# A change to a kernel

A Trainium2 kernel in raw Bass. Each change is traced through the code before it is run; then its result is given, and at the end why.

## The inputs

From the reference program:

~~~python
D_MODEL = 1024
BATCH = 1
SEQ = 512
DEPTH = 2
N_MIXERS = 2
N_A_LAYERS = (DEPTH + 1) // 2
N_B_LAYERS = DEPTH // 2
HEAD_DIM = 64
ATTN_SCALE = HEAD_DIM ** -0.5
A_DILATED = ((128, 1), (512, 4), (2048, 16))
A_N_GROUPS = 3
A_HEADS_PER_GROUP = D_MODEL // HEAD_DIM
A_HEADS = A_N_GROUPS * A_HEADS_PER_GROUP
A_GROUP_WIDTH = A_HEADS_PER_GROUP * HEAD_DIM
A_IN_COLS = A_N_GROUPS * 3 * A_GROUP_WIDTH
B_HEADS = D_MODEL // HEAD_DIM
B_WIDTH = B_HEADS * HEAD_DIM
B_IN_COLS = 3 * B_WIDTH + B_HEADS
Q_BLOCK = 128
REL_BUCKETS = 32
REL_MAX_DIST = 2048
N_GROUPS = 4
EXPERTS_PER_GROUP = 4
N_EXPERTS = N_GROUPS * EXPERTS_PER_GROUP
EXPERT_FF = D_MODEL // 4
TOP_K_IN_GROUP = 2
EPS = 1e-6
NEG_INF = -1e30
DEPTH_2 = 1
SSM_WIDTH = D_MODEL // 2
SSM_GROUP_SIZE = 16
SSM_GROUPS = SSM_WIDTH // SSM_GROUP_SIZE
SSM_STATE = 64
DT_MIN = 1e-3
DT_MAX = 1e-1
POOL_WIDTH = D_MODEL // 2
POOL_WINDOWS = (2, 4, 8, 16)
POOL_GROUPS = len(POOL_WINDOWS)
_drawn_inputs = setup_inputs
def setup_inputs(seed=0):
    out = dict(first_inputs(seed))
    for name, value in second_inputs(seed + 1).items():
        if name != "x":
            out[name + "_2"] = value
    return out
def setup_inputs(seed=0):
    import zlib
    import numpy as np
    out = dict(_drawn_inputs(seed))
    spreads = {}
    factors = {'norm_mix': 8.0,
     'norm_ffn': 4.099,
     'rel_bias': 4.679,
     'a_q_norm': 8.0,
     'a_k_norm': 8.0,
     'b_f_bias': 8.0,
     'b_q_norm': 8.0,
     'b_k_norm': 8.0,
     'router_group_b': 8.0,
     'router_expert_b': 8.0,
     'b_in_2': 40.01,
     'ssm_log_dt_2': 46.904,
     'ssm_lam_re_2': 64.0,
     'ssm_lam_im_2': 44.152,
     'ssm_b_re_2': 62.744,
     'ssm_b_im_2': 64.0,
     'ssm_c_re_2': 62.552,
     'ssm_c_im_2': 63.672,
     'ssm_b_glu_2': 64.0,
     'norm_g_2': 8.0,
     'ssm_d_2': 2.771,
     'ssm_w_glu_2': 7.877,
     'pool_scale_2': 8.0}
    for name, (base, spread) in spreads.items():
        noise = np.random.default_rng([zlib.crc32(name.encode()), seed]).standard_normal(out[name].shape)
        drawn = base * np.exp(spread * noise) if base else spread * noise
        out[name] = __import__('jax').numpy.asarray(drawn.astype(out[name].dtype))
    for name, factor in factors.items():
        out[name] = (out[name] * factor).astype(out[name].dtype)
    return out
~~~

## The kernel

This version passes the check below. Parts that the changes do not touch are left out, as marked.

~~~python
from contextlib import ExitStack
import numpy as np
import concourse.bass as bass
from concourse import mybir
F32 = mybir.dt.float32
F32R = mybir.dt.float32r
ALU = mybir.AluOpType
ACT = mybir.ActivationFunctionType
AX = mybir.AxisListType.X
P = 128
SEQ = 512
D = 1024
KT = D // P
TB = SEQ // P
HD = 64
HEADS = D // HD
PAIRS = HEADS // 2
GROUPS = 3
DILATION = (1, 4, 16)
N_EXP = 16
EPG = 4
FF = D // 4
EPS = 1e-6
NEG = -1.0e30
UNIT = KT * P
SLOTS = 6
SPLITS = 3
ARENA = 23616
DIAG = (384, 256, 64)
DIAG_AT = (0, 384, 640)
SSM_W = 512
SG = 32
SC = 16
SP_ = 64
# ... lines 35 to 41 stand in the diff
    at = 0
    for name, width in (("norm_mix", 16), ("norm_ffn", 16), ("c", 8), ("b_ada", 96), ("gains", 4),
                        ("f_bias", 1), ("norm_g", 8), ("b_in", 32), ("lam_re", ST), ("lam_im", ST),
                        ("log_dt", ST), ("ssm_d", 4), ("b_glu", 4), ("pool_scale", 4),
                        ("final_g", 8)):
        COLS[name] = (at, at + width)
        at += width
    return at
N_COLS = _columns()
def weight_order():
    order = [("w_ada0", n) for n in range(16)]
    ada = [("w_ada0", n) for n in range(16, 48)] + [("w_ada1", n) for n in range(48)]
    for f in range(PAIRS):
        for g in range(GROUPS):
            for c in range(3):
                order.append(("w_in0", (g * 3 + c) * PAIRS + f))
                order += [ada.pop(0) for _ in range(min(len(ada), ADA_AFTER[g][c]))]
    assert not ada
    order += [("w_out0", n) for n in range(KT)]
    def moe(layer):
        def expert(e):
            return [(f"w_{x}{layer}", 2 * e + n) for n in range(2) for x in ("gate", "up")]
        found = []
        for e in range(N_EXP):
            found += expert(e)
            if e % EPG == 0 and e:
                found += [(f"w_down{layer}", KT * (e // EPG - 1) + n) for n in range(KT)]
        return found + [(f"w_down{layer}", KT * 3 + n) for n in range(KT)]
    order += moe(0)
    order += [("w_in1", c * PAIRS + f) for f in range(PAIRS) for c in range(3)]
    order += [("w_out1", n) for n in range(KT)]
    order += moe(1)
    order += [("w_in2", n) for n in (*range(8), *range(12, 16), *range(8, 12), *range(16, 26))]
    order += [("w_glu", n) for n in range(2)]
    order += [("w_in2", n) for n in range(26, 32)]
    order += [(name, n) for n in range(4) for name in ("w_branch_a", "w_branch_b")]
    return order + [("w_out2", n) for n in range(KT)]
class Lane:
    def __init__(self, sem):
        self.sem, self.count, self.steps, self.reached = sem, 0, [], {}
    def wait(self, marks):
        for mark in marks:
            if mark is None:
                continue
            sem, value = mark
            if self.reached.get(sem.name, 0) < value:
                self.reached[sem.name] = value
                self.steps.append((None, (sem, value), {}, None))
    def do(self, instruction, *args, after=(), signal=True, **kw):
        self.wait(after)
        if not signal:
            self.steps.append((instruction, args, kw, None))
            return None
        self.count += 1
        self.steps.append((instruction, args, kw, (self.sem, 1)))
        return (self.sem, self.count)
    def last(self):
        return (self.sem, self.count) if self.count else None
    def play(self, engine):
        for instruction, args, kw, inc in self.steps:
            if instruction is None:
                engine.wait_ge(args[0], args[1])
            elif inc is None:
                instruction(*args, **kw)
            else:
                instruction(*args, **kw).then_inc(*inc)
class Rotation:
    def __init__(self, tiles):
        self.tiles, self.users, self.n = tiles, [[] for _ in tiles], -1
    def take(self):
        self.n += 1
        i = self.n % len(self.tiles)
        users, self.users[i] = self.users[i], []
        return i, self.tiles[i], users
    def used(self, i, *marks):
        self.users[i] += marks
def build(nc, a, out):
    ctx = ExitStack()
    with ctx:
        def sb(name, shape, dt=F32):
# ... lines 122 to 124 left out
        bank = [ctx.enter_context(nc.psum_tensor(f"bank{i}", [P, 512], F32)) for i in range(8)]
        pe, act, dve, pool = (Lane(sem(f"{n}_done")) for n in ("pe", "act", "dve", "pool"))
        sp = Lane(sem("sp_unused"))
        V, S, T, G = nc.vector, nc.scalar, nc.tensor, nc.gpsimd
        dma_count = {}
        def dma(lane, engine, dst, src, s, after=()):
            lane.wait(after)
            dma_count[s.name] = dma_count.get(s.name, 0) + 16
            lane.steps.append((engine.dma_start, (dst, src), {}, (s, 16)))
            return (s, dma_count[s.name])
        def everything():
            return [lane.last() for lane in (pe, act, dve, pool)]
# ... lines 137 to 140 left out
        mul, add, sub = ALU.mult, ALU.add, ALU.subtract
# ... lines 142 to 158 left out
        stat_m = sb("stat_m", [P, GROUPS, HEADS, TB])
        stat_n = sb("stat_n", [P, GROUPS, HEADS, TB])
        stat_d = sb("stat_d", [P, GROUPS, HEADS, TB])
# ... lines 162 to 165 left out
        arena = sb("arena", [P, ARENA])
# ... lines 167 to 174 left out
        def cut(at, shape):
            n = int(np.prod(shape))
            assert at + n <= ARENA, (at, n)
# ... lines 178 to 188 left out
        for dst, src in ((ident, "ident"), (halves, "halves")):
            const_in = dma(pool, G, dst[:, :], a[src], s_const)
# ... lines 191 to 197 left out
        def load_next():
            assert len(loaded) < SLOTS or len(loaded) - SLOTS in consumed
# ... lines 200 to 228 left out
        def next_unit(name, unit):
            n = used_n[0]
            assert order[n] == (name, unit), (order[n], name, unit)
# ... lines 232 to 243 left out
        class Unit:
# ... lines 245 to 253 left out
            def times(self, o, moving, after=(), cols=range(KT), first=True, last=True, final=True):
                pe.wait([self.ready, *after])
                steps = []
                for n, k in enumerate(cols):
                    high, low, mark = moving(n)
                    pe.wait([mark])
                    for q, (w, m) in enumerate(((self.low, high), (self.high, low), (self.high, high))):
                        start = first and n == 0 and q == 0
                        stop = last and n == len(cols) - 1 and q == 2
# ... lines 263 to 269 left out
        def halve(value, high, low, after, dst_free=(), engine=None):
# ... lines 271 to 277 left out
        e3 = dve.do(V.reciprocal, ada_in[:, :], ada_in[:, :], after=[e2])
# ... lines 279 to 285 left out
        def ada_unit(layer, unit, banks, products=ada_prod, multiplier=(pool, G)):
            n = next_unit(f"w_ada{layer}", unit)
            while len(loaded) <= n:
                load_next()
            while len(splits) <= n:
                splits.append(None)
                split_n[0] = len(splits)
            i, tile, arrived = loaded[n]
            pi, prod, pu = products.take()
            lane, e = multiplier
            m = lane.do(e.tensor_tensor, prod.rearrange("p (k n) -> p k n", n=P),
                        tile.rearrange("p (k n) -> p k n", n=P),
                        ada_in[:, :].unsqueeze(2).broadcast_to([P, KT, P]), mul,
                        after=[arrived, ada_ready, *pu])
            slots.used(i, m)
            consumed.add(n)
            si, part, su = ada_sum.take()
            m = dve.do(V.tensor_reduce, part[:, :], prod.rearrange("p (k n) -> p n k", n=P), AX, add,
                       after=[m, *su])
            products.used(pi, m)
            ada_pending.append((layer, unit, banks, si, part, m))
        ada_pending = []
        def ada_finish(keep=0):
# ... lines 309 to 312 left out
            for n, (layer, unit, banks, si, part, m) in enumerate(todo):
                done = matmuls([(b[:, n:n + 1], part[:, :], ones[:, 0:1], True, True)], [m, ones_set, *users])
                ada_sum.used(si, done)
            for n, (layer, unit, banks, si, part, m) in enumerate(todo):
# ... lines 317 to 327 left out
        class Norm:
# ... lines 329 to 343 left out
            def scale(self):
                ln_and_exp()
                self.sum_up()
                assert self.n == KT
# ... lines 348 to 385 left out
        mixed = cut(8704, [PAIRS, SEQ])
        bias2 = Rotation([cut(12800 + 1024 * i, [2, SEQ]) for i in range(2)])
        O = cut(14848, [2, GROUPS, SEQ])
        m_rows = cut(17920, [GROUPS, SEQ])
        d_rows = cut(19456, [GROUPS, SEQ])
# ... lines 391 to 406 left out
        class Projector:
# ... lines 408 to 411 left out
            def half(self, c, n):
                if n == 0:
                    self.unit = Unit(f"w_in{self.layer}", (self.g * 3 + c) * PAIRS + self.f)
# ... lines 415 to 446 left out
        tr_banks = Rotation([bank[5], bank[6]])
        out_free, o_free, rows_free, mixed_done = [], [[], []], [], []
        def attention(layer, g, f, side, proj):
# ... lines 450 to 457 left out
            if layer == 0:
                ti, bias_tile, bias_in_ = pair_bias[f]
                if g == 1 and f + 1 < PAIRS:
                    load_bias(f + 1)
            def v_turn():
                i, b, users = tr_banks.take()
# ... lines 464 to 466 left out
                tr_banks.used(i, mark)
                v_in.append(mark)
            def bias_of(hh, i, k0, w):
# ... lines 470 to 476 left out
                m = pool.do(G.tensor_scalar, tile[:, 0:w], table[:, 2 * f + hh, 0:w],
                            cq[:, i, 2 * f + hh:2 * f + hh + 1], None, add,
                            after=[*users, head_rows[2 * f + hh], cq_ready[0]])
                m = pool.do(G.affine_select, out=tile[:, w - P:w], in_=tile[:, w - P:w],
# ... lines 481 to 484 left out
            def logits(c, hh):
                rows = slice(HD * hh, HD * hh + HD)
                bi, b, users = logit_banks[hh].take()
                at, steps, places = 0, [], []
                for i, k0, w in chunks[c]:
                    steps.append((b[:, at:at + w], buf[rows, 0, P * i:P * i + P],
                                  buf[rows, 1, k0:k0 + w], True, True))
# ... lines 492 to 496 left out
                for i, k0, w, at in places:
                    bias, marks = bias_of(hh, i, k0, w)
                    if layer:
                        bias, j = bias
                    biased = dve.do(V.tensor_tensor_reduce, out=pt[:, at:at + w], in0=b[:, at:at + w],
                                    in1=bias, scale=1.0, scalar=-3.0e38, op0=add, op1=ALU.max,
                                    accum_out=stat_m[:, g, hx, i:i + 1], after=[done, *pusers, *marks])
                    if layer:
                        btile.used(j, biased)
                    elif g == GROUPS - 1:
                        bias2.used(ti, biased)
                logit_banks[hh].used(bi, biased)
                i0, n = places[0][0], len(places)
                cells[c, hh] = [pi, pt, places, dve.do(V.tensor_scalar, stat_n[:, g, hx, i0:i0 + n],
                                 stat_m[:, g, hx, i0:i0 + n], -1.0, None, mul, after=[biased])]
            def powers(c, hh):
                pi, pt, places, negated = cells[c, hh]
                hx = 2 * f + hh
                for i, k0, w, at in places:
                    powed = act.do(S.activation, pt[:, at:at + w], pt[:, at:at + w], ACT.Exp,
                                   bias=stat_n[:, g, hx, i:i + 1],
                                   accum_out=stat_d[:, g, hx, i:i + 1], after=[negated])
                cells[c, hh] = [pi, pt, places, powed]
                stats_done[0] = powed
            def turn(c, hh):
                pi, pt, places, powed = cells[c, hh]
                squares = [(i, k0 + s, at + s) for i, k0, w, at in places for s in range(0, w, P)]
                bi, b, users = tr_banks.take()
                done = transposes([(b[:, P * n:P * n + P], pt[:, at:at + P])
                                   for n, (i, k, at) in enumerate(squares)], [powed, *users])
                prob.used(pi, done)
                ti, tt, tusers = probT.take()
                w = P * len(squares)
                if hh:
                    copied = act.do(S.activation, tt[:, 0:w], b[:, 0:w], ACT.Copy, after=[done, *tusers])
                else:
                    copied = dve.do(V.tensor_copy, tt[:, 0:w], b[:, 0:w], after=[done, *tusers])
                tr_banks.used(bi, copied)
                cells[c, hh] = [ti, tt, squares, copied]
            def values(c, hh):
                ti, tt, squares, copied = cells[c, hh]
                rows = slice(HD * hh, HD * hh + HD)
                steps = []
                for n, (i, k, at) in enumerate(squares):
                    mine = [m for m, s in enumerate(squares) if s[0] == i]
                    steps.append((bank[7][rows, P * i:P * i + P],
                                  buf[:, 3, P * (k // P) + HD * hh:P * (k // P) + HD * hh + HD],
                                  tt[:, P * n:P * n + P], n == mine[0], n == mine[-1]))
                done = matmuls(steps, [copied, *v_in, *out_free])
                probT.used(ti, done)
                if c == len(chunks) - 1 and hh == 1:
                    o = O[:, f % 2, g, :] if layer == 0 else mixed[:, f, :]
                    mark = dve.do(V.tensor_copy, grouped(o, g), straight(bank[7][:, :], g),
                                  after=[done, *(o_free[f % 2] if layer == 0 and g == 0 else [])])
                    out_free[:] = [mark]
                    qk_free[side][:] = [done]
                    o_done[g] = mark
            def widen(src):
                vi, v, vu = vals.take()
                wide = dve.do(V.tensor_copy, v[:, :].rearrange("p (t h n) -> p t h n", t=TB, h=2),
                              src[:, g, 2 * f:2 * f + 2, :].rearrange("p h t -> p t h").unsqueeze(3)
                              .broadcast_to([P, TB, 2, HD]), after=[stats_done[0], *vu])
                return vi, v, wide
            def spread(widened, dst):
                vi, v, wide = widened
                i, b, users = tr_banks.take()
                done = matmuls([(b[:, P * t:P * t + P], v[:, P * t:P * t + P], ident[:, :], True, True)
                                for t in range(TB)], [wide, *users])
                vals.used(vi, done)
                if dst is None:
                    return i, b, done
                m = act.do(S.activation, grouped(dst, g), straight(b[:, :], g), ACT.Copy,
                           after=[done, *rows_free])
                tr_banks.used(i, m)
                return m
            widened = []
            def widen_all():
                if layer == 1:
                    d = stat_d[:, g, 2 * f:2 * f + 2, :]
                    stats_done[0] = dve.do(V.reciprocal, d, d, after=stats_done)
                widened.extend(widen(src) for src in ((stat_m, stat_d) if layer == 0 else (stat_d,)))
            def rows():
                if layer == 0:
                    row_marks.append(spread(widened[0], m_rows[:, g, :]))
                    row_marks.append(spread(widened[1], d_rows[:, g, :]))
                    return
                i, b, done = spread(widened[0], None)
                m = dve.do(V.tensor_tensor, mixed[:, f, :], mixed[:, f, :], b[:, :], mul,
                           after=[done, o_done[0]])
                tr_banks.used(i, m)
                mixed_done.append(m)
            def merge():
                if layer == 1 or g < GROUPS - 1:
                    return
                marks, row_marks[:] = list(row_marks), []
                top, part = merge_tmp[:, 0, :], merge_tmp[:, 1, :]
                def step(*args, after=()):
                    return dve.do(V.tensor_tensor, *args, after=[dve.last(), *after])
                step(top, m_rows[:, 0, :], m_rows[:, 1, :], ALU.max, after=[*marks, *rows_free])
                step(top, top, m_rows[:, 2, :], ALU.max)
                for j in range(GROUPS):
                    m = step(m_rows[:, j, :], m_rows[:, j, :], top, sub)
                def exponentials():
                    for j in range(GROUPS):
# ... lines 601 to 619 stand in the diff
                    o_free[f % 2] = [m]
                    mixed_done.append(m)
                o_marks = dict(o_done)
                deferred.append(exponentials)
            stages = [[] for _ in range(6)]
            n = len(chunks)
            gap = 1 if n == 3 else 2
            for at in range(6):
                for c, step in ((at - gap - 1, values), (at - gap, turn), (at - 1, powers), (at, logits)):
                    if 0 <= c < n:
                        for hh in range(2):
                            if step is powers and gap == 1:
                                continue
                            stages[at].append(lambda c=c, hh=hh, step=step: step(c, hh))
                            if step is logits and gap == 1:
                                stages[at].append(lambda c=c, hh=hh: powers(c, hh))
            stages[1 if gap == 2 else 0].append(v_turn)
            stages[n + 1].insert(0, widen_all)
            stages[n + 2].append(rows)
            stages[n + 2].append(merge)
            return stages
        proj_banks = Rotation([bank[0], bank[1]])
        o_done, stats_done, row_marks, pair_bias, deferred = {}, [None], [], {}, []
        cq_ready, head_rows = [None], {}
        def attend(layer, todo, h_in, extra):
            ln_and_exp()
            stages = []
            for n, (g, f) in enumerate([*todo, (None, None)]):
                if g is None:
                    mixed_in = []
                    ada_finish()
                    def mixed_halves(pairs):
                        for k in pairs:
                            m = halve(mixed[:, k, :], h_high[:, k, :], h_low[:, k, :],
                                      [mixed_done[k], projected])
                            mixed_in.append((h_high[:, k, :], h_low[:, k, :], m))
                    started = []
                    def start_unit(n, part):
                        if part == 0:
                            started.append((Unit(f"w_out{layer}", n, 2 - n), *proj_banks.take()))
                        unit, bi, b, users = started[n]
                        cols_ = range(4) if part == 0 else range(4, KT - 1)
                        unit.times(b[:, :], lambda k: mixed_in[cols_[k]], users, cols_, part == 0,
                                   False, False)
                    projected = pe.last()
                    mixed_halves(range(PAIRS - 1))
                    for n, stage in enumerate(stages):
                        for step in stage:
                            step()
                        if n < 4:
                            start_unit(n // 2, n % 2)
                    while deferred:
                        deferred.pop(0)()
                    mixed_halves([PAIRS - 1])
                    mixed_done.clear()
                    return lambda k: mixed_in[k], started
                proj = Projector(layer, g, f, n % 2, proj_banks, h_in)
                for c in range(3):
                    proj.half(c, 0)
                    if stages:
                        for step in stages.pop(0):
                            step()
                    for finish in proj.pending:
                        finish()
                    proj.pending = []
                    proj.half(c, 1)
                    extra(n, c)
                    if deferred:
                        deferred.pop(0)()
                    if stages:
                        for step in stages.pop(0):
                            step()
                assert not stages
                for finish in proj.pending:
                    finish()
                stages = attention(layer, g, f, n % 2, proj)
        def project_out(name, x_gate, src, banks, started=()):
            sums = Norm()
            for n in range(KT):
                if n < len(started):
                    unit, i, b, users = started[n]
                    done = unit.times(b[:, :], lambda k: src(KT - 1), [], [KT - 1], first=False)
                else:
                    i, b, users = banks.take()
                    done = linear(name, n, src, b[:, :], users)
                if x_gate is None:
                    m = dve.do(V.tensor_tensor, x[:, n, :], x[:, n, :], b[:, :], add, after=[done])
                else:
                    m = dve.do(V.scalar_tensor_tensor, x[:, n, :], b[:, :], x_gate(n), x[:, n, :], mul,
                               add, after=[done])
                if n >= len(started):
                    banks.used(i, m)
                sums.feed(n, m)
            return sums
        but2 = [bank[i] for i in (0, 1, 3, 4, 5, 6, 7)]
        but01 = [bank[i] for i in (3, 4, 5, 6, 7)]
        onehot = cut(8704, [704])[0:32, :]
        masked = cut(8704 + 704, [704])[0:16, :]
        rel = cut(8704 + 1408, [48])[0:32, :]
        diag = cut(8704 + 1472, [704])[0:16, :]
        for dst, src in ((onehot, "onehot"), (masked, "masked"), (rel, "rel_bias")):
            bias_in = dma(pool, G, dst, a[src], s_bias)
        for tile in bias2.tiles:
            cleared = pool.do(G.memset, tile[:, :, 384:512], NEG)
        diag_dram = a["diag_scratch"]
        flat = diag_dram.tensor
        def load_bias(f):
            def diagonals(at, rows, width):
                return bass.AP(flat, at + 2 * f * 704, [[1, rows], [704, 2], [1, width]])
            ti, tile, after = bias2.take()
            dma(act, S, tile[:, :, 0:256], diagonals(DIAG_AT[0], P, 256), s_table, [stored, cleared, *after])
            m = dma(act, S, tile[:, :, 256:384], diagonals(DIAG_AT[1], P, P), s_table)
            for q in range(4):
                m = dma(act, S, tile[32 * q:32 * q + 32, :, 480 - 32 * q:512 - 32 * q],
                        diagonals(DIAG_AT[2], 32, 32), s_table)
            pair_bias[f] = (ti, tile, m)
        s_table = sem("bias_tile_loaded")
        sums = Norm()
        for n in range(16):
            ada_unit(0, n, proj_banks, first_prod, (pool, G) if n % 3 == 0 else (dve, V))
            if n >= KT:
                sums.feed(n - KT, x_in)
            mod_ready = ada_finish(0 if n == 15 else 1) or None
        for g in range(GROUPS):
            w = slice(DIAG_AT[g], DIAG_AT[g] + DIAG[g])
            done = matmuls([(bank[3 + g][0:16, 0:DIAG[g]], rel[:, 16 * g:16 * g + 16], onehot[:, w],
                             True, True)], [bias_in])
            diag_done = dve.do(V.tensor_tensor, diag[:, w], bank[3 + g][0:16, 0:DIAG[g]], masked[:, w],
                               add, after=[done, bias_in])
        stored = dma(pool, G, diag_dram, diag, s_bias, [diag_done])
        h_in = modulated(0, 0, "norm_mix", sums, [mod_ready])
        load_bias(0)
        ada_left = [(0, n) for n in range(16, 48)] + [(1, n) for n in range(48)]
# ... lines 753 to 759 stand in the diff
        w_router_high = sb("w_router_high", [P, KT, 20], F32R)
        w_router_low = sb("w_router_low", [P, KT, 20], F32R)
        moe_done = []
        def moe(layer, sums, beside=lambda turn_, banks: None):
            at = 0
            router_w = cut(at, [KT, 20])
            router_b = cut(at + 160, [20])
            first = cut(at + 180, [4])
            lg = cut(at + 192, [TB, 20])
            small = {n: cut(at + 272 + 16 * i, [TB, 4]) for i, n in enumerate(
                ("ge", "oh", "es", "oh1", "oh2", "tmp"))}
            one = {n: cut(at + 400 + 4 * i, [TB]) for i, n in enumerate(
                ("gmax", "gsum", "gw", "best", "m1", "m2", "w1", "w2"))}
            quad = cut(at + 448, [TB, 4, 4])
            gates = cut(at + 512, [TB, N_EXP])
            gate_t = cut(at + 576, [SEQ])[0:16, :]
            router_rows = cut(at + 1088, [SEQ])[0:20, :]
            silu = Rotation([cut(at + 1600 + 512 * i, [SEQ]) for i in range(5)])
            s_router = sem(f"router{layer}_loaded")
            for dst, src in ((router_w, a[f"w_router{layer}"]), (router_b, a[f"b_router{layer}"]),
                             (first, a["first"])):
                router_in = dma(pool, G, dst, src, s_router, attended)
            h_in = modulated(layer, 1, "norm_ffn", sums, [router_in])
            rh = act.do(S.activation, w_router_high[:, :, :], router_w, ACT.Copy, after=[router_in])
            rl = dve.do(V.tensor_tensor, w_router_low[:, :, :], router_w,
                        w_router_high[:, :, :].bitcast(F32), sub, after=[rh])
            def router_logits():
                pe.wait([rl])
                for k in range(KT):
                    high, low, mark = h_in[k]
                    pe.wait([mark])
                    for q, (w, m) in enumerate(((w_router_low, high), (w_router_high, low),
                                                (w_router_high, high))):
                        done = pe.do(T.matmul, bank[3][0:20, :], w[:, k, :], m, start=k == 0 and q == 0,
                                     stop=k == KT - 1 and q == 2, signal=k == KT - 1 and q == 2)
                return act.do(S.activation, router_rows, bank[3][0:20, :], ACT.Copy, after=[done])
            def b3(v, n=4):
                return v.unsqueeze(2).broadcast_to([P, TB, n])
            def d(fn, *args, after=(), **kw):
                return dve.do(fn, *args, after=[dve.last(), *after], **kw)
            def route(logits_in):
                routed = transposes([(bank[3][:, 20 * t:20 * t + 20], router_rows[:, P * t:P * t + P])
                                     for t in range(TB)], [logits_in])
                d(V.tensor_tensor, lg, bank[3][:, 0:80].rearrange("p (t n) -> p t n", t=TB),
                  router_b.unsqueeze(1).broadcast_to([P, TB, 20]), add, after=[routed, router_in])
                lgg, lge = lg[:, :, 0:4], lg[:, :, 4:20].rearrange("p t (g e) -> p t g e", g=4)
                d(V.tensor_reduce, one["gmax"], lgg, AX, ALU.max)
                m = d(V.tensor_tensor, small["tmp"], lgg, b3(one["gmax"]), sub)
                e = act.do(S.activation, small["ge"], small["tmp"], ACT.Exp, after=[m])
                d(V.tensor_reduce, one["gsum"], small["ge"], AX, add, after=[e])
                d(V.reciprocal, one["gw"], one["gsum"])
                def pick(dst, values, best):
                    d(V.tensor_reduce, best, values, AX, ALU.max)
                    d(V.tensor_tensor, small["tmp"], values, b3(best), ALU.is_equal)
                    d(V.tensor_tensor, small["tmp"], small["tmp"],
                      first.unsqueeze(1).broadcast_to([P, TB, 4]), mul)
                    d(V.tensor_reduce, one["best"], small["tmp"], AX, ALU.max)
                    return d(V.tensor_tensor, dst, small["tmp"], b3(one["best"]), ALU.is_equal)
                pick(small["oh"], small["ge"], one["gmax"])
                d(V.tensor_tensor, quad, lge, small["oh"].unsqueeze(3).broadcast_to([P, TB, 4, 4]), mul)
                d(V.tensor_reduce, small["es"], quad.rearrange("p t g e -> p t e g"), AX, add)
                pick(small["oh1"], small["es"], one["m1"])
                d(V.scalar_tensor_tensor, small["es"], small["oh1"], -3.0e38, small["es"], mul, add)
                pick(small["oh2"], small["es"], one["m2"])
                m = d(V.tensor_tensor, one["w2"], one["m2"], one["m1"], sub)
                e = act.do(S.activation, one["w2"], one["w2"], ACT.Exp, after=[m])
                d(V.tensor_scalar, one["w1"], one["w2"], 1.0, None, add, after=[e])
                d(V.reciprocal, one["w1"], one["w1"])
                d(V.tensor_tensor, one["w1"], one["w1"], one["gw"], mul)
                d(V.tensor_tensor, one["w2"], one["w2"], one["w1"], mul)
                d(V.tensor_tensor, small["oh1"], small["oh1"], b3(one["w1"]), mul)
                d(V.tensor_tensor, small["oh2"], small["oh2"], b3(one["w2"]), mul)
                d(V.tensor_tensor, small["oh1"], small["oh1"], small["oh2"], add)
                m = d(V.tensor_tensor, gates.rearrange("p t (g e) -> p t g e", g=4),
                      small["oh"].unsqueeze(3).broadcast_to([P, TB, 4, 4]),
                      small["oh1"].unsqueeze(2).broadcast_to([P, TB, 4, 4]), mul)
                return m
            gates_ready = [None]
            banks = Rotation([bank[i] for i in (0, 1, 4, 5, 6, 7)])
            rows = [None]
            def gate_rows():
                done = transposes([(bank[3][0:16, P * t:P * t + P], gates[:, t, :]) for t in range(TB)],
                                  [gates_ready[0]])
                rows[0] = act.do(S.activation, gate_t, bank[3][0:16, :], ACT.Copy, after=[done])
# ... lines 844 to 857 left out
            def gated(e, parts):
# ... lines 859 to 862 left out
                spread_ = matmuls([(rb[:, :], ident[0:16, e:e + 1].broadcast_to([16, P]), gate_t,
                                    True, True)], [rows[0], *ru])
                for n, (si, st, m) in enumerate(parts):
# ... lines 866 to 868 left out
                    m = halve(st, high, low, [m], hid_free[side], (pool, G))
# ... lines 870 to 884 left out
            for e in range(N_EXP):
# ... lines 886 to 888 left out
                if e > 1:
                    gated(e - 1, parts.pop(e - 1))
# ... lines 891 to 894 left out
                if e == 1:
                    gated(0, parts.pop(0))
# ... lines 897 to 899 left out
            gated(N_EXP - 1, parts.pop(N_EXP - 1))
# ... lines 901 to 909 left out
        f_in = dma(pool, G, f_w, a["w_f"], s_f, moe_done)
        def forget():
            i, b, users = tr_banks.take()
            pe.wait([f_in, *users])
            for k in range(KT):
                high, low, mark = h_in[k]
                pe.wait([mark])
                for part, (w, v) in enumerate(((f_low, high), (f_high, low), (f_high, high))):
                    done = pe.do(T.matmul, b[0:16, :], w[:, k, 0:16], v, start=k == 0 and part == 0,
                                 stop=k == KT - 1 and part == 2, signal=k == KT - 1 and part == 2)
# ... lines 920 to 927 left out
            tr_banks.used(i, m)
        def turn_decay():
            i, b, users = tr_banks.take()
# ... lines 931 to 934 left out
            tr_banks.used(i, cq_ready[0])
        def decay_rows(e):
            i, b, users = tr_banks.take()
# ... lines 938 to 941 left out
            tr_banks.used(i, head_rows[e])
# ... lines 943 to 957 left out
        src, started = attend(1, [(0, f) for f in range(PAIRS)], h_in, more_decay)
# ... lines 959 to 978 left out
        def c(fn, *args, after=(), **kw):
            return dve.do(fn, *args, after=[dve.last(), *after], **kw)
# ... lines 981 to 990 left out
        def load_parameters():
            for dst, src in ((bre_t, "b_re"), (bim_t, "b_im"), (cre_t, "c_re"), (cim_t, "c_im")):
                ssm["in"] = dma(pool, G, dst, a[src], s_ssm, attended)
# ... lines 994 to 1019 left out
        def transition():
# ... lines 1021 to 1025 left out
            c(V.reciprocal, par["den"], par["den"])
# ... lines 1027 to 1043 left out
        def square(n):
            dst = (par["are"], par["aim"]) if n % 2 == 0 else (par["cre"], par["cim"])
            cmul(*dst, *squared[-1], *squared[-1], par["t1"], par["t2"])
            squared.append(dst)
# ... lines 1048 to 1060 left out
        def tap_rows(q, banks):
            for par_ in range(2):
                i, b, users = banks.take()
                steps = []
                for j in range(2):
                    g = 4 * q + 2 * j + par_
                    s_, rows = g // 2, slice(SP_ * (g % 2), SP_ * (g % 2) + SP_)
                    o = b[0:SC, P * j:P * j + P]
                    for n, (bb, ca) in enumerate(((bb_re, ca_re), (bb_im, ca_im))):
                        steps.append((o, bb[rows, s_, :], ca[rows, s_, 0:CH, :].rearrange("p n c -> p (n c)"),
# ... lines 1071 to 1076 left out
            if q == SG // 4 - 1:
                ssm["taps"] = dma(pool, G, tap_dram, taps, s_taps, [taps_in])
# ... lines 1079 to 1081 left out
        last_steps = [step for n in range(CH + 1) for step in
                      ((lambda n=n: output_weights(n)), (lambda n=n: delayed_inputs(n)))][:-1]
        def ssm_beside(turn_, banks):
            if turn_ < 25:
                if turn_ >= 4 and first_steps:
                    first_steps.pop(0)()
                return
            if turn_ < 32:
                assert not first_steps
                for step in last_steps[:3]:
                    step()
                del last_steps[:3]
                return
            assert not last_steps
            if turn_ == 32:
                ssm["experts"] = pool.last()
# ... lines 1098 to 1121 left out
        def project_in(n, dst, func, permuted=False, after=()):
# ... lines 1123 to 1125 left out
            if permuted:
                src = src.rearrange("p (c i) -> p i c", i=CH)
                dst = dst.rearrange("p (i c) -> p i c", i=CH)
            m = act.do(S.activation, dst, src, func, bias=col("b_in", n), after=[done, *after])
# ... lines 1130 to 1134 left out
        for n in range(4):
            ua_in.append(project_in(n, ua[:, n, :], ACT.Identity, True, [taps_stored]))
            src, dst = ((ba_re, bt_re), (ba_im, bt_im))[n // 2]
            for q in (8 * (n % 2), 8 * (n % 2) + 4):
# ... lines 1139 to 1142 left out
                m = act.do(S.activation, dst[:, q:q + 4, :].rearrange("p s n -> p (s n)"), b[:, :],
# ... lines 1144 to 1172 left out
        for dst, turned_b in ((w_re, bt_re), (w_im, bt_im)):
            for q in range(4):
# ... lines 1175 to 1178 left out
                for e in range(2):
                    rows_ = slice(SP_ * e, SP_ * e + SP_)
                    w_done = act.do(S.activation, dst[rows_, 4 * q:4 * q + 4, :],
# ... lines 1182 to 1185 left out
        toep_clear = pool.do(G.memset, toep, 0.0, after=[done])
        for i in range(CH):
            toep_in = dma(pool, G, toep[SC * i:SC * i + SC, :, SC * i:P],
                          tap_dram[:, :, 0:P - SC * i], s_taps, [taps_stored, toep_clear])
        edge_in = dma(pool, G, edge[:, :, :], a["edge"], s_edge)
# ... lines 1191 to 1197 left out
        c(V.tensor_tensor, tw1, w_re, rot_re, mul, after=[w_done])
# ... lines 1199 to 1204 left out
        for s_ in range(ST):
            for dst, src in ((w_re, s_re), (w_im, s_im)):
                scanned = dve.do(V.tensor_tensor_scan, dst[:, s_, :],
# ... lines 1208 to 1218 left out
        for half in range(2):
            for e in range(2):
                bi, b, users = r.take()
                steps = []
                for s_ in range(8):
                    sx = 8 * half + s_
                    g = 2 * sx + e
                    rows = slice(SP_ * e, SP_ * e + SP_)
                    o = b[:, NCH * s_:NCH * s_ + NCH]
                    steps.append((o, toep[:, g, :], u_chunks[:, g, :], True, False))
                    steps.append((o, ca_re[rows, sx, 1:, :].rearrange("p n c -> p (n c)"),
                                  s_re[rows, sx, :], False, False))
                    steps.append((o, ca_im[rows, sx, 1:, :].rearrange("p n c -> p (n c)"),
                                  s_im[rows, sx, :], False, True))
# ... lines 1233 to 1245 left out
        pool_in = dma(pool, G, pool_w, a["pool_w"], s_pool, [done])
        ub_in = [project_in(8 + n, ub[:, n, :], ACT.Identity, after=[s_done]) for n in range(4)]
        def window_means(gi):
            win, cur, span, flip = POOL_WINDOWS[gi], ub[:, gi, :], 1, 0
            while span < win:
                dst = (win_a, win_b)[flip]
                c(V.tensor_tensor, dst[:, span:], cur[:, span:], cur[:, 0:SEQ - span], add,
                  after=[ub_in[gi], y_out])
                c(V.tensor_copy, dst[:, 0:span], cur[:, 0:span])
                cur, span, flip = dst, 2 * span, 1 - flip
# ... lines 1256 to 1322 left out
        projected = pe.last()
# ... lines 1324 to 1330 left out
        for u in range(4):
# ... lines 1332 to 1343 left out
            for j in range(2):
                n = 2 * u + j
                m = pool.do(G.tensor_tensor, ga[:, n, :], ga[:, n, :], gb[:, n, :], add,
# ... lines 1347 to 1472 left out
~~~

## The check

Each version is built for the chip and then run in the instruction-level simulator with its race detector on. The run must end, and the outputs must be finite and agree with the reference within bounds. A version can fail by a data race, a semaphore race, a deadlock, NaN or inf, wrong values, a read of memory that it has not written, or a refusal by the build. The simulator fills memory that was never written with NaN and refuses most reads of bytes that still belong to an earlier tile.

## Change 1, to the kernel above

~~~diff
--- before.py
+++ after.py
@@ -35,7 +35,7 @@
 ST = SG * SP_ // P
 CH = 8
 NCH = SEQ // CH
-ADA_AFTER = ((1, 1, 0), (2, 1, 1), (2, 1, 1))
+ADA_AFTER = ((2, 1, 1), (1, 1, 0), (2, 1, 1))
 POOL_WINDOWS = (2, 4, 8, 16)
 COLS = {}
 def _columns():
@@ -601,19 +601,23 @@
                         e = act.do(S.activation, m_rows[:, j, :], m_rows[:, j, :], ACT.Exp, after=[m])
                     deferred.append(lambda: combine(e))
                 def combine(e):
+                    def on_pool(*args, after=()):
+                        return pool.do(G.tensor_tensor, *args, after=[pool.last(), *after])
+                    on = on_pool if f < PAIRS - 1 else step
+                    for j in range(GROUPS):
+                        on(d_rows[:, j, :], d_rows[:, j, :], m_rows[:, j, :], mul, after=[e, m])
+                        if j:
+                            total = on(d_rows[:, 0, :], d_rows[:, 0, :], d_rows[:, j, :], add)
                     for j in range(GROUPS):
                         dst = top if j == 0 else part
-                        pool.do(G.tensor_tensor, dst, O[:, f % 2, j, :], m_rows[:, j, :], mul,
-                                after=[pool.last(), e, m, o_marks[j]])
+                        on_pool(dst, O[:, f % 2, j, :], m_rows[:, j, :], mul, after=[o_marks[j]])
                         if j:
-                            added = pool.do(G.tensor_tensor, top, top, part, add, after=[pool.last()])
-                    for j in range(GROUPS):
-                        step(d_rows[:, j, :], d_rows[:, j, :], m_rows[:, j, :], mul, after=[e])
-                        if j:
-                            step(d_rows[:, 0, :], d_rows[:, 0, :], d_rows[:, j, :], add)
-                    dve.do(V.reciprocal, d_rows[:, 0, 0:256], d_rows[:, 0, 0:256], after=[dve.last()])
-                    deferred.append(lambda: divide(added))
-                def divide(added):
+                            added = on_pool(top, top, part, add)
+                    deferred.append(lambda: divide(total, added))
+                def divide(total, added):
+                    dve.do(V.reciprocal, d_rows[:, 0, 0:256], d_rows[:, 0, 0:256], after=[total])
+                    deferred.append(lambda: divide_end(added))
+                def divide_end(added):
                     dve.do(V.reciprocal, d_rows[:, 0, 256:], d_rows[:, 0, 256:])
                     m = step(mixed[:, f, :], top, d_rows[:, 0, :], mul, after=[added])
                     rows_free[:] = [m]
@@ -753,7 +757,7 @@
         def more_ada(n, c):
             ada_finish()
             for _ in range(min(ADA_AFTER[n % GROUPS][c], len(ada_left))):
-                ada_unit(*ada_left.pop(0), proj_banks)
+                ada_unit(*ada_left.pop(0), tr_banks)
         src, started = attend(0, [(g, f) for f in range(PAIRS) for g in range(GROUPS)], h_in, more_ada)
         attended = everything()
         sums = project_out("w_out0", lambda n: mod[:, 0, 16 + n:17 + n], src, Rotation(but01), started)
~~~

### Trace

1. The hunks, in order:
- `ADA_AFTER` becomes ((2,1,1),(1,1,0),(2,1,1)). It touches the order of weight units and the number of ada units after each projection third.
- `combine`/`divide`: for f < PAIRS-1 the products and sums on d_rows move from Vector to GpSimd. The two halves of the reciprocal move to `divide` and `divide_end`, which adds one deferred step. It touches m_rows, d_rows, top, part, O and mixed.
- `more_ada` passes tr_banks (banks 5, 6) in place of proj_banks (banks 0, 1).

2. Ada counts. One pair gives 4 + 2 + 4 = 10 units, and 8 pairs give 80. `weight_order` holds 32 + 48 = 80, so `assert not ada` holds. Both the order and `more_ada` index by (g, c), and attend's list runs g inside f, so the `next_unit` order agrees. The row sequence is the old one rotated, and its end (g=2, then w_out0) has the same last row. At most two units are pending between two `ada_finish` calls, as before. The lines of `load_next` and `next_unit` that choose the prefetch are left out.

3. Banks 5 and 6 for ada. Could a tr_banks take be open when `ada_finish` takes one? v_turn, turn and spread each take and mark inside one step. `spread(…, None)` is closed by `tr_banks.used(i, m)` in `rows`. The reader lines of `ada_finish` are left out. The last ada pending is finished before the last stages, which take both tr_banks again with their users. Nothing is found here.

4. Operands. GpSimd now reads and writes d_rows and reads m_rows, which are arena cuts in SBUF. The Trainium skill's PSUM page bars GpSimd from PSUM only, so these are legal. `total` is bound at j=1 and again at j=2. `m` inside `combine` is the closure from `merge` (the last subtraction), since `combine` assigns no m.

5. First pair, f=0, within `combine`. `on` is on_pool. The first call waits for e (the last Exp on Scalar) and m, then runs d_rows[0] *= m_rows[0]. d_rows was copied by Scalar before e, so e covers it. The later O products run behind that GpSimd wait, each with `pool.last()`. `divide` waits for total, and the final mul waits for added. Inside the chain the order holds for f < 7.

6. Last pair, f=7. `on` is step, so the d_rows products are Vector instructions and e and m are waited on by the Vector lane. The GpSimd calls are then:
`on_pool(dst, O[:, f % 2, j, :], m_rows[:, j, :], mul, after=[o_marks[j]])`
These wait for `pool.last()` and o_marks[j] only. The removed line had `after=[pool.last(), e, m, o_marks[j]]`. Could another wait on the GpSimd lane cover e? For f=7 the chain drains in `while deferred: deferred.pop(0)()`: exponentials, then combine at once. No GpSimd step is appended between them, and any earlier GpSimd step precedes the Exp entries, so it cannot carry their marks. o_marks[0] is the Vector copy of group 0, made long before the subtractions. Nothing therefore orders Scalar's Exp write of m_rows[:, 0, :] with GpSimd's read. Nor does anything order Vector's subtractions, which read top, with GpSimd's write of top at j=0. The engines are independent processors that meet only at semaphores, as the Trainium skill's architecture overview says. This is an unordered pair on every schedule.

7. Does the extra deferred step arrive too late for an earlier pair? The chunk-building lines are left out. For g=2, four blocks of 128 columns fit one 512-wide bank, so n=1 is likely and merge sits in stages[3]. For g=0, widths of 128 and then 256 give 896 columns, so n=2 is likely and rows sits in stages[4]. Each c runs one stage, then the deferred pop, then another stage. Trips:
- iteration (g=0, f=1): c=1 runs stage 2, pops, then runs stage 3, where merge of f=0 queues exponentials; c=2 pops exponentials.
- iteration (g=1, f=1): c=0 pops combine; c=1 pops divide, then stage 3 runs widen_all of g=0; c=2 runs stage 4, which is rows of (g=0, f=1), and only afterwards pops divide_end.

8. Formerly the whole divide was popped at c=1, so rows_free held its mark before stage 4. Now `spread(widened[1], d_rows[:, g, :])` with g=0 is appended with the stale rows_free; for f=1 that list is still empty. Scalar overwrites d_rows[:, 0, :] of pair 1 while these still need pair 0's sums:
`dve.do(V.reciprocal, d_rows[:, 0, 256:], d_rows[:, 0, 256:])`
`m = step(mixed[:, f, :], top, d_rows[:, 0, :], mul, after=[added])`
Neither waits for the Scalar copy, and the copy waits only for the matmul behind `wide`, a Vector step that precedes divide_end. On the printed lines this is a second unordered pair. It repeats for pairs 0 to 6 and would also damage values.

9. m_rows[0] in the same window. Scalar's spread of m_rows[0] follows `wide`, which follows the Vector reciprocal that waited on total. GpSimd's O products come after total, and `added` is waited on only in divide_end. The read of m_rows[0] by the first O product is therefore uncovered too.

10. Deadlock. Every mark refers to a step already appended, so the append order satisfies all the waits and no cycle arises among the printed lanes.

11. Weighing. The f=7 race stands on printed lines alone. The d_rows[0] fault in pairs 0 to 6 rests on the inferred chunk counts but is met earlier. Both are accesses to the same SBUF bytes that no semaphore on the printed lines orders. Wrong values would follow, but the race detector should stop the run first. The forecast is a data race, on d_rows or m_rows.

Verdict before the run: it fails with a data race (chance of passing: 3 in 100).

### Result

The version failed with a data race.

~~~text
RaceCondition: Single-core race (core 0)
READ(arena) without proper synchronization with prior op WRITE(arena) which is Activation instruction #658, but this READ is only synchronized with Activation instructions through #655.
Prior Instruction I-13785 : ACT Activation wait:S[pe_done]>=548 out=[dt.float32@arena_set+18432:[[23616, 128], [1, 4], [4, 128]]] in=[dt.float32@bank6_set:[[512, 128], [1, 512]], 0, 1, 0] func=ActivationFunctionType.Copy  update:S[act_done]++1
Current Instruction I-20220 :  PL TensorTensor wait:S[dve_done]>=750 out=[dt.float32@arena_set+21504:[[23616, 128], [1, 512]]] in=[dt.float32@arena_set+16896:[[23616, 128], [1, 512]], dt.float32@arena_set+18432:[[23616, 128], [1, 512]]] op=AluOpType.mult  update:S[pool_done]++1
~~~

## Trying a fix

Step 6 found it: GpSimd reads m_rows[:, 1, :] (arena 18432) with O[:, 1, 1, :] (16896), waiting for dve_done 750 but synchronized with Activation only through #655; the spread is #658. Restore e and m. Step 8's late divide_end also needs mending: exponentials calls combine directly, advancing the chain.

~~~diff
--- before.py
+++ after.py
@@ -600,5 +600,5 @@
                     for j in range(GROUPS):
                         e = act.do(S.activation, m_rows[:, j, :], m_rows[:, j, :], ACT.Exp, after=[m])
-                    deferred.append(lambda: combine(e))
+                    combine(e)
                 def combine(e):
                     def on_pool(*args, after=()):
@@ -611,5 +611,5 @@
                     for j in range(GROUPS):
                         dst = top if j == 0 else part
-                        on_pool(dst, O[:, f % 2, j, :], m_rows[:, j, :], mul, after=[o_marks[j]])
+                        on_pool(dst, O[:, f % 2, j, :], m_rows[:, j, :], mul, after=[e, m, o_marks[j]])
                         if j:
                             added = on_pool(top, top, part, add)
~~~

The wait for e covers the row copies, the Exp writes and the subtractions before the last pair's GpSimd products. With combine run inside exponentials, divide pops at c=0 and divide_end at c=1 of the g=1 iteration, so rows_free is fresh before stage 4. That timing rests on likely chunk counts. All marks are still appended earlier, so no deadlock is expected. The left-out reader lines of ada_finish on banks 5 and 6 are the remaining risk. Chance of passing: 87 in 100.

The patched version passed the check.

The pass bears out the missing waits. Restoring `e` and `m` cures the reported fault. `e` alone would do, since each Exp waited for `m`. Calling `combine(e)` directly gives up the deferred step between Exp and products. No run tested that hunk alone, and it rests on likely chunk counts, as the forecast says. No assert ties `divide_end` to the next pair's rows; one belongs there. The patched version was not run on a chip.

## Why change 1 failed

The rule is from the overview page of the Trainium skill: engines run in parallel and meet only at semaphores. For f=7 `step` takes the waits for `e` and `m` on Vector, which orders nothing on GpSimd. In the earlier kernel `e, m` stood in the wait of the GpSimd product itself. On a chip the last pair could weight O with wrong rows.

A deferred step has a rule too: `rows_free` must carry the mark of one pair's last use before the next pair's `spread` takes it, or another wait must order that `spread` after the last use. The earlier two-part divide likely met it at c=1.

The trace in hindsight. The forecast was right, and step 6 decided it. It named "Scalar's Exp write of m_rows[:, 0, :]"; the report names the Copy into `m_rows[:, 1, :]`, left open by the same missing wait. Step 11's "is met earlier" did not hold: the report names the last pair. Steps 7 and 8 rest on left-out chunk code. Their late `divide_end` is unreported; whether it races or gives wrong values is unsettled, since left-out lines may order Vector behind the copy. The patched version likely does not have it, because `combine(e)` now runs one pop earlier. Step 3 also leans on unprinted lines. Step 9's "uncovered too" is false by step 7's own timing. `combine` is popped at c=0 of the g=1 iteration, and at c=1 `ada_unit` puts a product behind it on the GpSimd lane. The Vector `tensor_reduce` of that unit waits for this product and comes before `wide`, so Scalar's spread of `m_rows[:, 0, :]` is ordered after the O products.

To carry over. When a helper chooses the engine by a condition, follow each branch and check that instructions fixed to one engine still carry the waits that the first chosen call supplied. When a deferred chain gains a step, recount its pops against the next writer of its buffers.
